# A change to a kernel

A Trainium2 kernel in raw Bass. Each change is traced through the code before it is run; then its result is given, and at the end why.

## The inputs

From the reference program:

~~~python
D_MODEL = 1024
BATCH = 1
SEQ = 512
DEPTH = 2
N_HEADS = 8
Q_LORA = 256
KV_LORA = 128
QK_NOPE = 64
QK_ROPE = 32
QK_DIM = QK_NOPE + QK_ROPE
V_DIM = 64
ATTN_WIDTH = N_HEADS * V_DIM
ROPE_THETA = 10000.0
Q_BLOCK = 128
D_SSM = 512
GROUP_CH = 16
N_GROUPS = D_SSM // GROUP_CH
STATE = 64
DT_MIN = 0.001
DT_MAX = 0.1
D_FF = ((8 * D_MODEL + 3 * 256 - 1) // (3 * 256)) * 256
IN_COLS = Q_LORA + KV_LORA + QK_ROPE + D_SSM + 2 * D_MODEL
EPS = 1e-6
kernel_name = "mla_s5_gated_hybrid_encoder"
_drawn_inputs = setup_inputs
def setup_inputs(seed: int = 0) -> dict:
    key = jax.random.key(seed)
    ks = jax.random.split(key, 32)
    def nrm(k, shape, fan_in):
        return jax.random.normal(k, shape, jnp.float32) * (fan_in ** -0.5)
    def gain(k, shape):
        return 1.0 + 0.02 * jax.random.normal(k, shape, jnp.float32)
    L = DEPTH
    n_idx = jnp.arange(STATE, dtype=jnp.float32)
    lam_re = -0.5 + 0.01 * jax.random.normal(ks[15], (L, 2, N_GROUPS, STATE), jnp.float32)
    lam_im = math.pi * n_idx + 0.01 * jax.random.normal(ks[16], (L, 2, N_GROUPS, STATE), jnp.float32)
    log_dt = jax.random.uniform(ks[17], (L, 2, N_GROUPS), jnp.float32,
                                minval=math.log(DT_MIN), maxval=math.log(DT_MAX))
    return {
        "x": jax.random.normal(ks[0], (BATCH, SEQ, D_MODEL), jnp.float32),
        "norm1_g": gain(ks[1], (L, D_MODEL)),
        "w_in": nrm(ks[2], (L, D_MODEL, IN_COLS), D_MODEL),
        "q_lat_g": gain(ks[3], (L, Q_LORA)),
        "w_uq": nrm(ks[4], (L, Q_LORA, N_HEADS * QK_DIM), Q_LORA),
        "kv_lat_g": gain(ks[5], (L, KV_LORA)),
        "w_uk": nrm(ks[6], (L, KV_LORA, N_HEADS * QK_NOPE), KV_LORA),
        "w_uv": nrm(ks[7], (L, KV_LORA, N_HEADS * V_DIM), KV_LORA),
        "q_norm_g": gain(ks[8], (L, QK_DIM)),
        "k_norm_g": gain(ks[9], (L, QK_DIM)),
        "w_attn_up": nrm(ks[10], (L, ATTN_WIDTH, D_MODEL), ATTN_WIDTH),
        "ssm_lam_re": lam_re,
        "ssm_lam_im": lam_im,
        "ssm_log_dt": log_dt,
        "ssm_b_re": nrm(ks[11], (L, 2, N_GROUPS, STATE, GROUP_CH), 2 * GROUP_CH),
        "ssm_b_im": nrm(ks[12], (L, 2, N_GROUPS, STATE, GROUP_CH), 2 * GROUP_CH),
        "ssm_c_re": nrm(ks[13], (L, 2, N_GROUPS, GROUP_CH, STATE), 2 * STATE),
        "ssm_c_im": nrm(ks[14], (L, 2, N_GROUPS, GROUP_CH, STATE), 2 * STATE),
        "ssm_d": jax.random.normal(ks[18], (L, D_SSM), jnp.float32),
        "w_glu": nrm(ks[19], (L, D_SSM, 2 * D_MODEL), D_SSM),
        "w_o": nrm(ks[20], (L, D_MODEL, D_MODEL), D_MODEL),
        "norm2_g": gain(ks[21], (L, D_MODEL)),
        "w_ffn_gate": nrm(ks[22], (L, D_MODEL, D_FF), D_MODEL),
        "w_ffn_up": nrm(ks[23], (L, D_MODEL, D_FF), D_MODEL),
        "w_ffn_down": nrm(ks[24], (L, D_FF, D_MODEL), D_FF),
    }
def setup_inputs(seed=0):
    import zlib
    import numpy as np
    out = dict(_drawn_inputs(seed))
    spreads = {}
    factors = {'norm1_g': 7.756,
     'q_lat_g': 8.0,
     'kv_lat_g': 8.0,
     'q_norm_g': 8.0,
     'k_norm_g': 8.0,
     'ssm_lam_re': 8.0,
     'ssm_b_re': 3.269,
     'ssm_b_im': 3.287,
     'ssm_c_re': 3.261,
     'ssm_c_im': 3.247,
     'norm2_g': 2.679}
    for name, (base, spread) in spreads.items():
        noise = np.random.default_rng([zlib.crc32(name.encode()), seed]).standard_normal(out[name].shape)
        drawn = base * np.exp(spread * noise) if base else spread * noise
        out[name] = jnp.asarray(drawn.astype(out[name].dtype))
    for name, factor in factors.items():
        out[name] = (out[name] * factor).astype(out[name].dtype)
    return out
~~~

## The kernel

This version passes the check below. Parts that the changes do not touch are left out, as marked.

~~~python
from contextlib import ExitStack
import numpy as np
import concourse.bass as bass
from concourse import mybir
ALU = mybir.AluOpType
ACT = mybir.ActivationFunctionType
AX = mybir.AxisListType
F32 = mybir.dt.float32
F32R = mybir.dt.float32r
P = 128
D_MODEL, SEQ, DEPTH = 1024, 512, 2
HEADS, QK, NOPE, ROPE, VD = 8, 96, 64, 32, 64
Q_LORA, KV_LORA = 256, 128
D_SSM, GCH, STATE = 512, 16, 64
D_FF = ((8 * D_MODEL + 3 * 256 - 1) // (3 * 256)) * 256
EPS = 1e-6
THETA = 10000.0
KT = D_MODEL // P
TT = SEQ // P
QC, LC = Q_LORA // P, (Q_LORA + KV_LORA) // P
LAT = Q_LORA + KV_LORA + ROPE
HALF = ROPE // 2
PAIRS = HEADS // 2
UNITS = 2 * TT
FB = D_FF // P
CHUNK = P // GCH
NCH = SEQ // CHUNK
BLOCKS = D_SSM // P
BG = P // GCH
PG = BG // 2
C8 = PG * 2
NPW = CHUNK + 1
KW = (2 * CHUNK - 1) * GCH
HC = D_MODEL // 2
S_U, S_LAT, S_GATE, S_ATT, S_UP, S_GLU, S_WO, S_FFN, S_DOWN = 0, 4, 8, 24, 28, 32, 40, 48, 92
SLABS = 116
RING = 4
STAGES = 2
AHEAD = 3
DOWN_SLABS = 12
C32 = BLOCKS * C8
PAR = 3 * C32 + 2 * C32 * GCH
DEEP = 3
QKV = 2 * (QK + NOPE + VD)
QKC = 2 * (QK + NOPE)
GCOLS = 2 * KT + LC
SM_SCALE = 1.0 / float(np.sqrt(QK))
MAGIC = 12582912.0
TWO_PI = 2 * np.pi
PI_A, PI_B = 6.28125, 0.00193500518798828125
PI_C = TWO_PI - PI_A - PI_B
PI_IN = 3.1415925
def build(nc, xT, stream, gcols, gqk, grows, dskip, params, cmat, rope, ident_in, out):
    with ExitStack() as ctx:
        def sem(name):
            return ctx.enter_context(nc.semaphore(name))
        def sb(name, shape, dt=F32):
            return ctx.enter_context(nc.sbuf_tensor(name, shape, dt))
        X = sb("X", [P, KT, SEQ])
# ... lines 60 to 71 left out
        SS = sb("SS", [P, SEQ])
        RS = sb("RS", [P, SEQ])
# ... lines 74 to 81 left out
        KD = sb("KD", [GCH, BG * GCH])
        KR = sb("KR", [P, TT, ROPE])
# ... lines 84 to 87 left out
        ARENA = 109 * 1024
        ctx.enter_context(nc.sbuf_tensor("arena", [P, ARENA // 4 + 8], F32))
        class Region:
            def __init__(self, at):
                self.at = at
            def take(self, name, shape, dt=F32):
                size = int(np.prod(shape[1:])) * 4
                size = (size + 31) // 32 * 32
                assert self.at + size <= ARENA, (name, self.at, size)
                t = nc.alloc_sbuf_tensor_at(name, shape, dt, offset=arena_at + self.at)
                self.at += size
                return t
        XGB = KT * SEQ * 4 * 2
# ... lines 101 to 113 left out
        LZ = r.take("LZ", [P, TT, LAT])
        U = r.take("U", [P, BG, NCH])
        Call = r.take("Call", [P, BLOCKS, 2, C8 * GCH])
        rot = r.take("rot", [P, 3, C32])
        pwc = r.take("pwc", [P, 2, C32, NPW])
        pwi = r.take("pwi", [P, 2, C32, CHUNK])
        BB = r.take("BB", [P, 2, C32, GCH])
        BBb = r.take("BBb", [P, 2, C8, GCH])
        tmpp = r.take("tmpp", [P, 2, C8 // 2, P])
        BPI = r.take("BPI", [P, 2, C8, P])
        work_at = r.at
        work = r.take("work", [P, 2, C8 * NPW * GCH])
        in_at = r.at
        InT = r.take("InT", [P, 2, C8, P])
        CP = r.take("CP", [P, 2, C8, NPW * GCH])
        TR = r.take("TR", [P, 2, C8, NCH])
        decay = r.take("decay", [P, C8, NCH])
        S = r.take("S", [P, 2, C8, NCH])
        Toep = r.take("Toep", [P, BG, P])
        Kf = Region(work_at).take("Kf", [GCH, BG, KW])
        r2 = Region(in_at)
        RV = r2.take("RV", [P, 2, C8 * NCH])
        RT = r2.take("RT", [P, 2, C8 * NCH])
# ... lines 137 to 142 left out
        uT = Region(r.at - BG * P * 4).take("uT", [P, CHUNK, NCH])
        r2 = Region(r.at - BG * P * 4 - C8 * NCH * 8 - C8 * NCH * 12)
        lsq = r2.take("lsq", [P, TT, LAT])
        ssm_end = r.at
# ... lines 147 to 151 left out
        QW = r.take("QW", [P, TT, 2, QK])
        KW_ = r.take("KW_", [P, TT, 2, QK])
# ... lines 154 to 177 left out
        u_scr = nc.dram_tensor("u_scr", [BLOCKS, CHUNK, P, NCH], F32).ap()
        y_scr = nc.dram_tensor("y_scr", [BLOCKS, P, SEQ], F32).ap()
        ps = ctx.enter_context(nc.psum_tensor("ps", [P, 8, SEQ], F32))
# ... lines 181 to 219 left out
        k_ready = sem("k_ready")
        toep_loaded = sem("toep_loaded")
        v_ps = sem("v_ps")
        s_ready = sem("s_ready")
        y_done = sem("y_done")
        y_copied = sem("y_copied")
        yt_ps = sem("yt_ps")
# ... lines 227 to 268 left out
        TURN = ((0, 0), (2, 1), (1, 6), (3, 7))
        block = ctx.enter_context(nc.Block())
        @block.sync
        def _(sp):
            for k in range(KT):
                sp.dma_start(X[:, k, :], xT[k]).then_inc(x_loaded, 16)
                if k < STAGES:
                    sp.dma_start(stage[:, k, :], stream[k]).then_inc(staged[k], 16)
            with sp.Fori(1, DEPTH * SLABS // STAGES) as i:
                for s in range(STAGES):
                    sp.wait_ge(wl_ready, STAGES * i + (s + 1 - STAGES))
# ... lines 280 to 285 left out
        def _(pool):
# ... lines 287 to 289 left out
            def remainder(n, s):
                pool.wait_ge(wh_ready, n + 1)
                pool.wait_ge(slab_done, n + 1)
                pool.tensor_tensor(wl[:, s, :], stage[:, s % STAGES, :], wh[:, s, :].bitcast(F32),
                                   ALU.subtract).then_inc(wl_ready, 1)
            with pool.Fori(0, DEPTH) as l:
                for n in range(S_GATE):
                    remainder(SLABS * l + n, n % RING)
                with pool.Fori(0, BLOCKS) as b:
                    for half in range(2):
                        if half == 0:
                            pool.wait_ge(pow_ready, l + 1)
                            pool.wait_ge(inT_ps, BLOCKS * l + b + 1)
                            pool.sem_inc(pool_entered, 1)
                        c0 = C8 // 2 * half
                        sh = [P, C8 // 2, CHUNK, GCH]
                        cols = bass.ds(C8 * b + c0, C8 // 2)
                        o = [BPI[:, r, c0:c0 + C8 // 2, :].rearrange("p c (s g) -> p c s g", g=GCH) for r in range(2)]
                        w = [pwi[:, r, cols, :][:, :, :, None].broadcast_to(sh) for r in range(2)]
                        a = [BB[:, r, cols, :][:, :, None, :].broadcast_to(sh) for r in range(2)]
                        t = [tmpp[:, r].rearrange("p c (s g) -> p c s g", g=GCH) for r in range(2)]
                        pool.tensor_tensor(o[0], a[0], w[0], ALU.mult)
# ... lines 312 to 322 left out
                def normed(n):
                    pool.wait_ge(qk_inv, n + 1)
                    pool.sem_inc(pool_entered, 1)
                    r2 = [ast[:, c, :].rearrange("p (t h) -> p t h", h=2) for c in range(2)]
                    pool.tensor_tensor(QW[:], qkv[:, :, 0:2 * QK].rearrange("p t (h q) -> p t h q", h=2),
                       r2[0][:, :, :, None].broadcast_to([P, TT, 2, QK]), ALU.mult)
                    pool.tensor_tensor(KW_[:, :, :, 0:NOPE], qkv[:, :, 2 * QK:QKC].rearrange("p t (h q) -> p t h q", h=2),
                       r2[1][:, :, :, None].broadcast_to([P, TT, 2, NOPE]), ALU.mult)
                    pool.tensor_tensor(KW_[:, :, :, NOPE:QK], KR[:, :, None, :].broadcast_to([P, TT, 2, ROPE]),
                       r2[1][:, :, :, None].broadcast_to([P, TT, 2, ROPE]), ALU.mult)
                    pool.drain()
                def rotated():
                    q1, q2 = QW[:, :, :, NOPE:NOPE + HALF], QW[:, :, :, NOPE + HALF:QK]
                    cs = [ctab[:, c, :, None, :].broadcast_to([P, TT, 2, HALF]) for c in range(4)]
                    for o, a, w in ((0, q1, cs[0]), (1, q2, cs[1]), (2, q2, cs[2]), (3, q1, cs[3])):
                        pool.tensor_tensor(rt[:, o], a, w, ALU.mult)
                    pool.drain()
                    pool.tensor_tensor(q1, rt[:, 0], rt[:, 1], ALU.subtract)
                    pool.tensor_tensor(q2, rt[:, 2], rt[:, 3], ALU.add)
                    pool.drain().then_inc(qk_ready, 1)
                def v_rest(n):
                    pool.wait_ge(vh_ready, n + 1)
                    pool.tensor_tensor(vl[:], qkv[:, :, QKC:QKV], vh[:].bitcast(F32), ALU.subtract).then_inc(v_ready, 1)
                normed(PAIRS * l)
                rotated()
                v_rest(PAIRS * l)
                with pool.Fori(0, PAIRS - 1) as hp:
                    normed(PAIRS * l + hp + 1)
                    rotated()
                    v_rest(PAIRS * l + hp + 1)
                with pool.Fori(0, (SLABS - S_UP) // RING) as i:
                    for s in range(RING):
                        remainder(SLABS * l + S_UP + RING * i + s, s)
        @block.scalar
        def _(act):
            def copy(o, i, **kw):
                return act.activation(o, i, ACT.Copy, **kw)
            def split(l, n, j):
                act.wait_ge(staged[j % STAGES], 16 * (SLABS // STAGES * l + 1) + 8 * (n - j % STAGES))
                act.wait_ge(slab_done, SLABS * l + n + 1)
                copy(wh[:, j, :], stage[:, j % STAGES, :]).then_inc(wh_ready, 1)
# ... lines 364 to 366 left out
            act.sem_inc(y_sent, 16)
            act.sem_inc(toep_loaded, 128)
            with act.Fori(0, DEPTH) as l:
                act.wait_ge(slab_done, RING + SLABS * l)
                act.dma_start(gcol[:], gcols[l]).then_inc(gain_loaded, 16)
# ... lines 372 to 420 left out
                act.wait_ge(u_sent, 64 * l + 64)
                with act.Fori(0, BLOCKS) as b:
                    act.dma_start(U[:].rearrange("p g k -> p (g k)"),
                                  u_scr[b].rearrange("s (c g) k -> (s c) (g k)", g=BG)).then_inc(u_loaded, 16)
# ... lines 425 to 430 left out
                    for j in range(4):
                        split(l, S_GATE + AHEAD + 4 * b + j, (AHEAD + j) % RING)
                        if j == 1:
# ... lines 434 to 440 left out
                            for s in range(CHUNK):
                                at = (CHUNK - 1 - s) * GCH
                                act.dma_start(Toep[s * GCH:(s + 1) * GCH, :, :], Kf[:, :, at:at + P])\
                                   .then_inc(toep_loaded, 16)
                        if j == 3:
                            act.wait_ge(y_done, BLOCKS * l + b + 2)
                            for gi in range(2):
                                last = copy(Yb[:].rearrange("k s (g c) -> k g s c", c=GCH)[:, gi::2, :, :],
# ... lines 449 to 462 left out
                def raw(n, t):
                    act.wait_ge(qkv_ps, TT * n + t + 1)
                    copy(qkv[:, t, :], ps[:, 6 + t % 2, 0:QKV]).then_inc(qkv_copied, 1)
                def squares(n):
                    act.wait_ge(qkv_copied, TT * n + TT)
                    act.activation(qks[:], qkv[:, :, 0:QKC], ACT.Square).then_inc(qk_sq, 1)
                def root(n):
                    act.wait_ge(qk_ss, n + 1)
                    act.activation(ast[:], ast[:], ACT.Sqrt, bias=eps[:], scale=1.0 / QK).then_inc(qk_rms, 1)
                def turned(n):
                    for i, (c, bank) in enumerate(TURN):
                        act.wait_ge(qkT_ps, 4 * n + i + 1)
                        copy(qkTh[:, c, :], ps[0:QK, bank, :], scale=gcol2[:, c // 2:c // 2 + 1]).then_inc(qkTh_ready, 1)
# ... lines 476 to 516 left out
                turned(PAIRS * l)
                with act.Fori(0, PAIRS - 1) as hp:
                    units(hp, False)
                units(PAIRS - 1, True)
                act.wait_ge(o_ready, PAIRS * l + PAIRS + 1)
                act.wait_ge(y_sent, 16 * (BLOCKS * l + BLOCKS + 1))
                act.dma_start(yT[:].rearrange("p b s k -> p b (s k)"),
                              y_scr.rearrange("b p n -> p b n")).then_inc(y_loaded, 16)
                for j in range(4):
# ... lines 526 to 530 left out
                    act.activation(gel[:, j % 2, :].rearrange("p (k s) -> p s k", s=CHUNK), yT[:, j, :, :],
                                   ACT.Gelu_apprx_tanh).then_inc(gelu_ready, 1)
                with act.Fori(0, KT // 4) as i:
                    for j in range(4):
                        m = 4 * i + j
# ... lines 536 to 538 left out
                        act.activation(sig[:, j % 2, :], ps[:, 5 + 2 * (j % 2), :], ACT.Sigmoid).then_inc(sig_ready, 1)
                with act.Fori(0, KT // 4) as i:
                    for j in range(4):
                        m = 4 * i + j
                        split(l, S_WO + AHEAD + m, (AHEAD + j) % RING)
                        act.wait_ge(xm_ready, KT * l + m + 5)
                        act.wait_ge(x2_ready, KT * l + m + 1)
                        copy(xg2h[:, m, :], X[:, m, :], scale=gcol[:, bass.ds(m + KT, 1)])
                        act.activation(sq[:, j % 2, :], X[:, m, :], ACT.Square).then_inc(x2h_ready, 1)
                act.wait_ge(stat_ready, 2 * l + 2)
                act.activation(RS[:], ps[:, 0, :], ACT.Sqrt, bias=eps[:], scale=1.0 / D_MODEL).then_inc(rms_ready, 1)
                with act.Fori(0, FB // 2) as i:
                    for j in range(4):
                        split(l, S_FFN + AHEAD + 4 * i + j, (AHEAD + j) % RING)
                        if j % 2:
# ... lines 554 to 557 left out
                            copy(hidh[:, 2 * i + b, :], hid[:, b, :]).then_inc(hidh_ready, 1)
                with act.Fori(0, 5) as i:
                    for j in range(4):
                        split(l, S_DOWN + AHEAD + 4 * i + j, (AHEAD + j) % RING)
                split(l, SLABS - 1, RING - 1)
        @block.vector
        def _(dve):
            tt, ts, stt, cp = dve.tensor_tensor, dve.tensor_scalar, dve.scalar_tensor_tensor, dve.tensor_copy
            MUL, ADD, SUB = ALU.mult, ALU.add, ALU.subtract
            def complex_product(o, a, b, t):
                tt(o[0], a[0], b[0], MUL)
                tt(o[1], a[0], b[1], MUL)
                tt(t[0], a[1], b[1], MUL)
                tt(t[1], a[1], b[0], MUL)
                dve.drain()
                tt(o[0], o[0], t[0], SUB)
                return tt(o[1], o[1], t[1], ADD)
            for s, n in ((gate_free, 2), (o_ready, 1), (up_free, 4), (mix_ready, 2), (xm_ready, 4), (x2_ready, 2), (ffn_free, 2)):
                dve.sem_inc(s, n)
            dve.wait_ge(x_loaded, 16 * KT)
            dve.sem_inc(x_ready, KT)
            with dve.Fori(0, DEPTH) as l:
                for k in range(KT):
                    dve.wait_ge(xh_ready, KT * l + k + 1)
                    stt(xgl[:, k, :], X[:, k, :], gcol[:, k:k + 1], xgh[:, k, :].bitcast(F32), MUL, SUB)
                    if k == 0:
                        cp(SS[:], sq[:, 0, :]).then_inc(xg_ready, 1)
                    else:
                        tt(SS[:], SS[:], sq[:, k % 2, :], ADD).then_inc(xg_ready, 1)
                    dve.drain()
                f = lambda i, n=1: small[:, i, :] if n == 1 else small[:, i:i + n, :]
                lre, lim = par[:, 0:C32], par[:, C32:2 * C32]
                Bv = par[:, 3 * C32:PAR].rearrange("p (r c g) -> p r c g", r=2, c=C32)
                dve.wait_ge(dt_ready, l + 1)
                tt(f(1), lre, f(0), MUL)
                tt(f(13), lim, f(0), MUL)
                dve.drain()
                ts(f(14), f(13), float(CHUNK), None, MUL)
                dve.drain()
                ts(f(15, 2), f(13, 2), 1.0 / TWO_PI, MAGIC, MUL, ADD)
                dve.drain()
                ts(f(15, 2), f(15, 2), MAGIC, None, SUB)
                dve.drain()
                for c in (PI_A, PI_B, PI_C):
                    stt(f(13, 2), f(15, 2), -c, f(13, 2), MUL, ADD)
                    dve.drain()
                ts(f(3, 2), f(13, 2), PI_IN, -PI_IN, ALU.min, ALU.max)
                dve.drain()
                ts(f(5, 2), f(3, 2), -1.0, None, MUL)
                dve.drain()
                tt(f(5, 2), f(5, 2), f(3, 2), ALU.min)
                dve.drain()
                ts(f(5, 2), f(5, 2), TWO_PI / 4, None, ADD).then_inc(ang_ready, 1)
                dve.wait_ge(rms_ready, 2 * l + 1)
                dve.reciprocal(RS[:], RS[:]).then_inc(rs_ready, 1)
                dve.drain()
                for j in range(4):
                    dve.wait_ge(slab_done, RING + SLABS * l + S_U + j + 1)
                    if j:
                        dve.wait_ge(u_sent, 64 * l + 16 * j)
                    tt(uT[:].rearrange("p s k -> p k s"), ps[:, j, :].rearrange("p (k s) -> p k s", s=CHUNK),
                       RS[:].rearrange("p (k s) -> p k s", s=CHUNK), MUL).then_inc(u_taken, 1)
                    if j == 1:
                        dve.wait_ge(rcol_ps, l + 1)
                        cp(rscol[:], ps[:, 5, 0::P]).then_inc(rcol_ready, 1)
                        dve.wait_ge(trig_ready, l + 1)
                        tt(f(17), f(7), f(11), MUL)
                        tt(f(18), f(7), f(9), MUL)
                        tt(f(20), lre, lre, MUL)
                        tt(f(21), lim, lim, MUL)
                        dve.drain()
                        ts(f(19), f(17), 1.0, None, SUB)
                        tt(f(20), f(20), f(21), ADD)
                        dve.drain()
                        dve.reciprocal(f(20), f(20))
                        tt(f(22), f(19), lre, MUL)
                        tt(f(23), f(18), lim, MUL)
                        tt(f(24), f(18), lre, MUL)
                        tt(f(25), f(19), lim, MUL)
                        dve.drain()
                        tt(f(22), f(22), f(23), ADD)
                        tt(f(24), f(24), f(25), SUB)
                        dve.memset(pwr[:, 0, :, 0], 1.0)
                        dve.memset(pwr[:, 1, :, 0], 0.0)
                        cp(pwr[:, :, :, 1], f(17, 2))
                        dve.drain()
                        tt(f(22), f(22), f(20), MUL)
                        tt(f(24), f(24), f(20), MUL)
                        for m in (1, 2, 4):
                            w = [pwr[:, r, :, m:m + 1].broadcast_to([P, C32, m]) for r in range(2)]
                            a = [pwr[:, r, :, 1:m + 1] for r in range(2)]
                            o = [pwr[:, r, :, m + 1:2 * m + 1] for r in range(2)]
                            t = [work[:, r, 0:C32 * m].rearrange("p (c m) -> p c m", m=m) for r in range(2)]
                            complex_product(o, a, w, t)
                            dve.drain()
                        w = [f(22 + 2 * r)[:, :, None].broadcast_to([P, C32, GCH]) for r in range(2)]
                        t = [work[:, r, 0:C32 * GCH].rearrange("p (c g) -> p c g", g=GCH) for r in range(2)]
                        complex_product([BB[:, 0], BB[:, 1]], [Bv[:, 0], Bv[:, 1]], w, t)
                        for r in range(2):
                            cp(pwi[:, r, 0::2, :], pwr[:, r, 0::2, CHUNK - 1::-1])
                            cp(pwi[:, r, 1::2, :], pwr[:, r, 1::2, 0:CHUNK])
                            cp(pwc[:, r, 0::2, :], pwr[:, r, 0::2, :])
                            last = cp(pwc[:, r, 1::2, :], pwr[:, r, 1::2, ::-1])
                        dve.drain().then_inc(pow_ready, 1)
                dve.wait_ge(lat_rms, l + 1)
                dve.reciprocal(lst[:], lst[:])
                kr = LZ[:, :, LC * P:LAT]
                tt(kr, kr, grow[:, 1:2, :].broadcast_to([P, TT, ROPE]), MUL)
                dve.drain()
                for t in range(TT):
                    ts(LZ[:, t, 0:Q_LORA], LZ[:, t, 0:Q_LORA], lst[:, 0, t:t + 1], None, MUL)
                    ts(LZ[:, t, Q_LORA:LC * P], LZ[:, t, Q_LORA:LC * P], lst[:, 1, t:t + 1], None, MUL)
                k1_, k2_ = LZ[:, :, LC * P:LC * P + HALF], LZ[:, :, LC * P + HALF:LAT]
                cos, sin = csb[:, 0, :, :], csb[:, 1, :, :]
                for o, a, b in ((0, k1_, cos), (1, k2_, sin), (2, k2_, cos), (3, k1_, sin)):
                    tt(krt[:, o, :, :], a, b, MUL)
                dve.drain()
                tt(KR[:, :, 0:HALF], krt[:, 0, :, :], krt[:, 1, :, :], SUB)
                tt(KR[:, :, HALF:ROPE], krt[:, 2, :, :], krt[:, 3, :, :], ADD)
                for o, trig, g in ((0, cos, 0), (1, sin, 1), (2, cos, 1), (3, sin, 0)):
                    tt(ctab[:, o, :, :], trig, grow[:, 0:1, g * HALF:(g + 1) * HALF].broadcast_to([P, TT, HALF]), MUL)
                dve.drain().then_inc(latn_ready, 1)
                def gate(b, j):
                    dve.wait_ge(slab_done, RING + SLABS * l + S_GATE + 4 * b + (j + 1))
                    tt(gates[:, 4 * b + j, :], ps[:, j % 2, :], RS[:], MUL).then_inc(gate_free, 1)
                with dve.Fori(0, BLOCKS) as b:
                    cols = bass.ds(C8 * b, C8)
                    cp(TR[:, 0, :, 0], rot[:, 2, cols])
                    cp(TR[:, 1, :, 0], rot[:, 1, cols])
                    cp(decay[:], rot[:, 0, cols][:, :, None].broadcast_to([P, C8, NCH]))
                    dve.drain()
                    dve.memset(decay[:, :, 0], 0.0)
                    m = 1
                    while m < NCH:
                        w = [TR[:, r, :, m - 1:m].broadcast_to([P, C8, m]) for r in range(2)]
                        a = [TR[:, r, :, 0:m] for r in range(2)]
                        o = [TR[:, r, :, m:2 * m] for r in range(2)]
                        t = [work[:, r, 0:C8 * m].rearrange("p (c m) -> p c m", m=m) for r in range(2)]
                        if m == 1:
                            dve.wait_ge(toep_loaded, 128 * (BLOCKS * l + b + 1))
                        complex_product(o, a, w, t)
                        dve.drain()
                        m *= 2
                    sh = [P, C8, NPW, GCH]
                    o = [CP[:, r].rearrange("p c (s g) -> p c s g", g=GCH) for r in range(2)]
                    w = [pwc[:, r, cols, :][:, :, :, None].broadcast_to(sh) for r in range(2)]
                    a = [Call[:, bass.ds(b, 1), r, :].rearrange("p o (c g) -> p (o c) g", g=GCH)[:, :, None, :]
                         .broadcast_to(sh) for r in range(2)]
                    t = [work[:, r, :].rearrange("p (c s g) -> p c s g", s=NPW, g=GCH) for r in range(2)]
                    tt(t[0], a[1], w[1], MUL)
                    tt(t[1], a[1], w[0], MUL)
                    dve.wait_ge(y_done, BLOCKS * l + b + 1)
                    tt(o[0], a[0], w[0], MUL)
                    tt(o[1], a[0], w[1], MUL)
                    cp(BBb[:], BB[:, :, cols, :])
                    dve.drain()
                    c0, c1 = (CP[:, r].rearrange("p c q -> p (c q)") for r in range(2))
                    tt(c0, c0, work[:, 0, :], SUB)
                    stt(c1, c1, -1.0, work[:, 1, :], MUL, SUB).then_inc(cp_ready, 1)
                    gate(b, 0)
                    dve.drain()
                    dve.wait_ge(v_ps, BLOCKS * l + b + 1)
                    T0, T1 = (TR[:, r].rearrange("p c k -> p (c k)") for r in range(2))
                    tt(RV[:, 0, :], ps[:, 2, :], T0, MUL)
                    tt(RV[:, 1, :], ps[:, 3, :], T0, MUL)
                    tt(RT[:, 0, :], ps[:, 3, :], T1, MUL)
                    tt(RT[:, 1, :], ps[:, 2, :], T1, MUL)
                    dve.drain()
                    tt(RV[:, 0, :], RV[:, 0, :], RT[:, 0, :], ADD)
                    tt(RV[:, 1, :], RV[:, 1, :], RT[:, 1, :], SUB)
                    dve.drain()
                    dec = decay[:].rearrange("p c k -> p (c k)")
                    for r in range(2):
                        dve.tensor_tensor_scan(RT[:, r, :], dec, RV[:, r, :], 0.0, MUL, ADD)
                    dve.memset(S[:, :, 0::2, 0], 0.0)
                    dve.memset(S[:, :, 1::2, NCH - 1], 0.0)
                    dve.drain()
                    tt(RV[:, 0, :], RT[:, 0, :], T0, MUL)
                    tt(RV[:, 1, :], RT[:, 1, :], T0, MUL)
                    dve.drain()
                    tt(RT[:, 0, :], RT[:, 0, :], T1, MUL)
                    tt(RT[:, 1, :], RT[:, 1, :], T1, MUL)
                    dve.drain()
                    for r, op in ((0, SUB), (1, ADD)):
                        a, b_ = (w.rearrange("p (c k) -> p c k", k=NCH) for w in (RV[:, r, :], RT[:, 1 - r, :]))
                        tt(S[:, r, 0::2, 1:NCH], a[:, 0::2, 0:NCH - 1], b_[:, 0::2, 0:NCH - 1], op)
                        last = tt(S[:, r, 1::2, 0:NCH - 1], a[:, 1::2, NCH - 2::-1], b_[:, 1::2, NCH - 2::-1], op)
                    last.then_inc(s_ready, 1)
                    dve.wait_ge(k_copied, BLOCKS * l + b + 1)
                    mid = (CHUNK - 1) * GCH
                    kd = KD[:].rearrange("p (g c) -> p g c", c=GCH)
                    tt(kd, ident[0:GCH, None, 0:GCH].broadcast_to([GCH, BG, GCH]),
                       dsk[:, bass.ds(BG * (BLOCKS * l + b), BG)][:, :, None].broadcast_to([GCH, BG, GCH]), MUL)
                    for gi in range(2):
                        kv = ps[0:GCH, 4 + 2 * gi:6 + 2 * gi, :].rearrange("p b (h c) -> p (b h) c", h=2)
                        tt(Kf[:, gi::2, mid:P], Kf[:, gi::2, mid:P], kv[:, :, 0:GCH], ADD)
                    dve.drain()
                    tt(Kf[:, :, mid:P], Kf[:, :, mid:P], kd, ADD).then_inc(k_ready, 1)
                    gate(b, 1)
                    gate(b, 2)
                    gate(b, 3)
                    dve.drain()
                dve.wait_ge(latTh_ready, l + 1)
                for c in range(LC):
                    last = stt(latTl[:, c, :], ps[:, 5 + c, :], gcol[:, 2 * KT + c:2 * KT + c + 1],
                               latTh[:, c, :].bitcast(F32), MUL, SUB)
                last.then_inc(latT_ready, 1)
                def sums(n):
                    dve.wait_ge(qk_sq, n + 1)
                    dve.tensor_reduce(ast[:, 0, :], qks[:, :, 0:2 * QK].rearrange("p t (h q) -> p t h q", h=2),
                                      AX.X, ADD)
                    dve.tensor_reduce(ast[:, 1, :], qks[:, :, 2 * QK:QKC].rearrange("p t (h q) -> p t h q", h=2),
                                      AX.X, ADD)
                    dve.drain()
                    k2 = ast[:, 1, :].rearrange("p (t h) -> p t h", h=2)
                    tt(k2, k2, kss[:, :, None].broadcast_to([P, TT, 2]), ADD).then_inc(qk_ss, 1)
                def inverse(n):
                    dve.wait_ge(qk_rms, n + 1)
                    dve.reciprocal(ast[:], ast[:]).then_inc(qk_inv, 1)
                def turned(n):
                    for i, (c, bank) in enumerate(TURN):
                        dve.wait_ge(qkTh_ready, 4 * n + (i + 1))
                        stt(qkTl[:, c, :], ps[0:QK, bank, :], gcol2[:, c // 2:c // 2 + 1],
                            qkTh[:, c, :].bitcast(F32), MUL, SUB).then_inc(qkT_ready, 1)
                def output(hp):
                    dve.wait_ge(oh_ready, PAIRS * l + hp + 1)
                    tt(oTl[0:VD, hp, :], ps[0:VD, 4, :], oTh[0:VD, hp, :].bitcast(F32), SUB)
                    tt(oTl[VD:P, hp, :], ps[VD:P, 5, :], oTh[VD:P, hp, :].bitcast(F32), SUB).then_inc(o_ready, 1)
                def units(hp, first=False, last=False):
                    n = PAIRS * l + hp
                    for u in range(UNITS + 2):
                        at = UNITS * n + u
                        if u < UNITS:
                            e = u % DEEP
                            dve.wait_ge(score_ps, at + 1)
                            dve.reduce_max(mxs[:, e:e + 1], ps[:, u % 2, :], AX.X)
                            dve.drain()
                            ts(nmx[:, e:e + 1], mxs[:, e:e + 1], -SM_SCALE, None, MUL).then_inc(max_ready, 1)
                        if 1 <= u <= UNITS:
                            e = (u - 1) % DEEP
                            dve.wait_ge(exp_ready, at)
                            dve.reciprocal(prc[:, e:e + 1], psm[:, e:e + 1])
                            dve.drain()
                            ts(prob[:, e, :], prob[:, e, :], prc[:, e:e + 1], None, MUL).then_inc(prob_ready, 1)
                        if u == 1 and not first:
                            output(hp - 1)
                        if u >= 2:
                            v = u - 2
                            o = (slice(None), v // 2 % 2, slice(None), slice(v % 2 * P, (v % 2 + 1) * P))
                            dve.wait_ge(pTh_ready, at - 1)
                            tt(pTl[o], ps[:, 2 + v % 2, :].rearrange("p (t q) -> p t q", q=P),
                               pTh[o].bitcast(F32), SUB).then_inc(pT_ready, 1)
                        if not last:
                            if u == 1 + TT:
                                sums(n + 1)
                            if u == 2 + TT:
                                inverse(n + 1)
                    if not last:
                        turned(n + 1)
                sums(PAIRS * l)
                inverse(PAIRS * l)
                turned(PAIRS * l)
                units(0, first=True)
                with dve.Fori(1, PAIRS - 1) as hp:
                    units(hp)
                units(PAIRS - 1, last=True)
                output(PAIRS - 1)
                dve.wait_ge(gate_done, 2 * KT * l + 2 * KT)
                for j in range(4):
                    dve.wait_ge(slab_done, RING + SLABS * l + S_UP + j + 1)
                    for c in range(2):
                        m = 2 * j + c
                        tt(gates[:, m, :], gates[:, m, :], ps[:, 2 * (j % 2) + c, :], MUL).then_inc(up_free, 1)
                    dve.wait_ge(gelu_ready, BLOCKS * l + j + 1)
                    cp(gyh[:, j, :], gel[:, j % 2, :])
                    dve.drain()
                    tt(gyl[:, j, :], gel[:, j % 2, :], gyh[:, j, :].bitcast(F32), SUB).then_inc(gy_ready, 1)
                with dve.Fori(0, KT // 4) as i:
                    for j in range(4):
                        m = 4 * i + j
                        mx = mix[:, j % 2, :]
                        dve.drain()
                        dve.wait_ge(sig_ready, KT * l + m + 1)
                        tt(mx, ps[:, 4 + 2 * (j % 2), :], sig[:, j % 2, :], MUL)
                        dve.drain()
                        tt(mx, mx, gates[:, KT + m, :], MUL)
                        dve.drain()
                        tt(mx, mx, gates[:, m, :], ADD)
                        dve.drain()
                        cp(mixh[:, m, :], mx)
                        dve.drain()
                        tt(mixl[:, m, :], mx, mixh[:, m, :].bitcast(F32), SUB).then_inc(mix_ready, 1)
                dve.memset(SS[:], 0.0)
                with dve.Fori(0, KT // 4) as i:
                    for j in range(4):
                        m = 4 * i + j
                        dve.wait_ge(slab_done, RING + SLABS * l + S_WO + 1 + m)
                        tt(X[:, m, :], X[:, m, :], ps[:, j, :], ADD).then_inc(xm_ready, 1)
                        dve.drain()
                        dve.wait_ge(x2h_ready, KT * l + m + 1)
                        stt(xg2l[:, m, :], X[:, m, :], gcol[:, bass.ds(m + KT, 1)], xg2h[:, m, :].bitcast(F32), MUL, SUB)
                        tt(SS[:], SS[:], sq[:, j % 2, :], ADD).then_inc(x2_ready, 1)
                dve.wait_ge(rms_ready, 2 * l + 2)
                dve.reciprocal(RS[:], RS[:]).then_inc(rs_ready, 1)
                dve.drain()
                with dve.Fori(0, FB // 2) as i:
                    for b in range(2):
                        at = FB * l + 2 * i + (b + 1)
                        dve.wait_ge(slab_done, RING + SLABS * l + S_FFN + 4 * i + (2 * b + 1))
                        tt(act1[:, b, :], ps[:, 4 + 2 * b, :], RS[:], MUL).then_inc(gn_ready, 1)
                        dve.wait_ge(slab_done, RING + SLABS * l + S_FFN + 4 * i + (2 * b + 2))
                        tt(act2[:], ps[:, 5 + 2 * b, :], RS[:], MUL).then_inc(ffn_free, 1)
                        dve.drain()
                        dve.wait_ge(silu_ready, at)
                        tt(hid[:, b, :], act1[:, b, :], act2[:], MUL).then_inc(hid_ready, 1)
                        dve.drain()
                        dve.wait_ge(hidh_ready, at)
                        tt(hidl[:, 2 * i + b, :], hid[:, b, :], hidh[:, 2 * i + b, :].bitcast(F32), SUB)\
                            .then_inc(hidl_ready, 1)
                for h in range(2):
                    dve.wait_ge(slab_done, RING + SLABS * l + S_DOWN + DOWN_SLABS * (h + 1))
                    for c in range(KT // 2):
                        m = KT // 2 * h + c
# ... lines 881 to 883 left out
        def _(pe):
            def products(o, wt, x, start, stop):
                pe.matmul(o, wt[0], x[0], start=start, stop=False)
                pe.matmul(o, wt[0], x[1], start=False, stop=False)
                return pe.matmul(o, wt[1], x[0], start=False, stop=stop)
            def weight(s, a, n):
                return wh[:, s, a:a + n], wl[:, s, a:a + n]
            def enter():
                pe.sem_inc(entered, 1)
            pe.sem_inc(slab_done, RING)
            pe.sem_inc(y_done, 1)
            pe.sem_inc(inT_ps, 1)
            pe.wait_ge(const_loaded, 48)
            pe.wait_ge(const_set, 1)
            with pe.Fori(0, DEPTH) as l:
                def ready(n):
                    pe.wait_ge(wl_ready, SLABS * l + n + 1)
                for j in range(4):
# ... lines 902 to 908 left out
                    if j == 0:
                        pe.matmul(ps[:, 4, :], ones[:], SS[:], start=True, stop=True).then_inc(stat_ready, 1)
                    if j == 1:
                        pe.wait_ge(rs_ready, 2 * l + 1)
# ... lines 913 to 927 left out
                enter()
                with pe.Fori(0, BLOCKS) as b:
                    nb = BLOCKS * l + b + 1
                    def gate(j):
                        ready(S_GATE + 4 * b + j)
                        pe.wait_ge(gate_free, 2 * KT * l + 4 * b + (j + 1))
                        for k in range(KT):
                            last = products(ps[:, j % 2, :], weight(j, k * P, P), (xgh[:, k, :], xgl[:, k, :]),
                                            k == 0, k == KT - 1)
                        last.then_inc(slab_done, 1)
                    pe.wait_ge(bpi_ready, 2 * nb)
                    for r in range(2):
                        for c in range(C8):
                            last = pe.transpose(ps[:, 4 + 2 * r + c // 4, (c % 4) * P:(c % 4 + 1) * P],
                                                BPI[:, r, c, :], ident[:])
# ... lines 943 to 947 left out
                    for q in range(PG):
                        for gi in range(2):
                            for d in range(2):
                                c = 2 * q + d
                                rhs = U[:, 2 * q + gi, ::-1] if d else U[:, 2 * q + gi, :]
                                for r in range(2):
                                    last = pe.matmul(ps[gi * STATE:(gi + 1) * STATE, 2 + r, c * NCH:(c + 1) * NCH],
                                                     InT[:, r, c, gi * STATE:(gi + 1) * STATE], rhs,
                                                     start=True, stop=True)
                    last.then_inc(v_ps, 1)
                    pe.wait_ge(cp_ready, nb)
# ... lines 959 to 970 left out
                    gate(2)
                    pe.wait_ge(toep_loaded, 128 * (nb + 1))
                    pe.wait_ge(s_ready, nb)
                    enter()
                    for gi in range(2):
                        h = slice(gi * STATE, (gi + 1) * STATE)
                        for q in range(PG):
                            o = ps[0:NCH, 2 + gi, q * P:(q + 1) * P]
                            pe.matmul(o, U[:, 2 * q + gi, :], Toep[:, 2 * q + gi, :], start=True, stop=False)
                            for d in range(2):
                                c = 2 * q + d
                                at = (1 - d) * GCH
                                for r in range(2):
                                    last = pe.matmul(o, S[h, r, c, :], CP[h, r, c, at:at + P], start=False,
                                                     stop=(d == 1 and r == 1))
                    last.then_inc(y_done, 1)
                    gate(3)
                    pe.wait_ge(y_copied, nb)
# ... lines 989 to 1002 left out
                def qkv_tile(hp, t):
# ... lines 1004 to 1014 left out
                    last = products(o[:, 2 * QK:QKV], (latTh[:, QC, tok], latTl[:, QC, tok]),
                                    [w[:, 4 * QK:4 * QK + 2 * P] for w in wp], True, True)
                    last.then_inc(qkv_ps, 1)
                def turn(n):
                    pe.wait_ge(qk_ready, n + 1)
                    pe.sem_inc(slab_done, 1)
                    for c, bank in TURN:
                        for t in range(TT):
                            last = pe.transpose(ps[0:QK, bank, t * P:(t + 1) * P], (QW, KW_)[c // 2][:, t, c % 2, :],
                                                ident[:])
                        last.then_inc(qkT_ps, 1)
                def units(hp, last_pair):
                    n = PAIRS * l + hp
                    for u in range(UNITS + 3):
                        at = UNITS * n + u
                        if u < UNITS:
# ... lines 1031 to 1035 left out
                            products(ps[:, u % 2, :], (qkTh[:, h, tok], qkTl[:, h, tok]),
                                     (qkTh[:, 2 + h, :], qkTl[:, 2 + h, :]), True, True).then_inc(score_ps, 1)
                        if not last_pair and 1 <= u <= TT:
                            if u == 1:
# ... lines 1040 to 1066 left out
                turn(PAIRS * l)
                with pe.Fori(0, PAIRS - 1) as hp:
                    units(hp, False)
                units(PAIRS - 1, True)
                pe.wait_ge(o_ready, PAIRS * l + PAIRS + 1)
                for j in range(4):
# ... lines 1073 to 1080 left out
                enter()
                with pe.Fori(0, KT // 4) as i:
                    for j in range(4):
                        ready(S_GLU + 4 * i + j)
# ... lines 1085 to 1091 left out
                enter()
                with pe.Fori(0, KT // 4) as i:
                    for j in range(4):
                        ready(S_WO + 4 * i + j)
# ... lines 1096 to 1100 left out
                pe.wait_ge(x2_ready, KT * l + KT + 2)
                pe.matmul(ps[:, 0, :], ones[:], SS[:], start=True, stop=True).then_inc(stat_ready, 1)
                with pe.Fori(0, FB // 2) as i:
                    for j in range(4):
                        ready(S_FFN + 4 * i + j)
# ... lines 1106 to 1125 left out
def lay_out(x, norm1_g, w_in, q_lat_g, w_uq, kv_lat_g, w_uk, w_uv, q_norm_g, k_norm_g,
            w_attn_up, ssm_lam_re, ssm_lam_im, ssm_log_dt, ssm_b_re, ssm_b_im, ssm_c_re,
            ssm_c_im, ssm_d, w_glu, w_o, norm2_g, w_ffn_gate, w_ffn_up, w_ffn_down):
    L = DEPTH
    def cols(w, n):
        _, k, m = w.shape
        return w.reshape(L, k // P, P, m // n, n).transpose(0, 3, 2, 1, 4)
    stream = np.zeros((L, SLABS, P, 1024), np.float32)
    def put(at, n, parts, col=0):
        parts = parts.reshape(L, n, P, -1)
        stream[:, at:at + n, :, col:col + parts.shape[-1]] = parts
    w_u = w_in[:, :, LAT:LAT + D_SSM].reshape(L, D_MODEL, BLOCKS, BG, GCH).transpose(0, 1, 2, 4, 3)
    put(S_U, 4, cols(w_u.reshape(L, D_MODEL, D_SSM), P))
    put(S_LAT, 4, w_in[:, :, :LAT].reshape(L, 4, 2, P, LAT).transpose(0, 1, 3, 2, 4))
    put(S_GATE, 2 * KT, cols(w_in[:, :, LAT + D_SSM:], P))
    put(S_ATT, PAIRS, cols(w_uq, 2 * QK))
    put(S_ATT, PAIRS, cols(w_uk, P), 4 * QK)
    put(S_ATT, PAIRS, cols(w_uv, P), 4 * QK + P)
    put(S_UP, 4, cols(w_attn_up, 2 * P))
    glu = np.concatenate([cols(w_glu[:, :, :D_MODEL], P), cols(w_glu[:, :, D_MODEL:], P)], -1)
    put(S_GLU, KT, glu)
    put(S_WO, KT, cols(w_o, P))
    put(S_FFN, 2 * FB, np.stack([cols(w_ffn_gate, P), cols(w_ffn_up, P)], 2))
    down = w_ffn_down.reshape(L, FB, P, 2, HC).transpose(0, 3, 2, 1, 4)
    for h in range(2):
# ... lines 1151 to 1154 left out
    def column(g):
        return g.reshape(L, -1, P).transpose(0, 2, 1)
# ... lines 1157 to 1161 left out
    def state(a):
        a = a.reshape((L, 2, BLOCKS, PG, 2, STATE, -1))
        return a.transpose(0, 4, 5, 2, 3, 1, 6).reshape(L, P, BLOCKS, -1)
# ... lines 1165 to 1176 left out
def kernel(**inputs):
    import concourse.bacc as bacc
    from concourse.bass_utils import run_bass_kernel_spmd
    data = lay_out(**{k: np.asarray(v) for k, v in inputs.items()})
    nc = bacc.Bacc("TRN2", target_bir_lowering=False, num_devices=1)
    arrays, args = {}, []
    for name, a in data.items():
        a = np.ascontiguousarray(a)
        arrays[f"in_{name}"] = a
        args.append(nc.dram_tensor(f"in_{name}", a.shape, mybir.dt.from_np(a.dtype), kind="ExternalInput").ap())
    args.append(nc.dram_tensor("out_x", (KT, P, SEQ), F32, kind="ExternalOutput").ap())
# ... lines 1188 to 1191 left out
~~~

## The check

Each version is built for the chip and then run in the instruction-level simulator with its race detector on. The run must end, and the outputs must be finite and agree with the reference within bounds. A version can fail by a data race, a semaphore race, a deadlock, NaN or inf, wrong values, a read of memory that it has not written, or a refusal by the build. The simulator fills memory that was never written with NaN and refuses most reads of bytes that still belong to an earlier tile.

## Change 1, to the kernel above

~~~diff
--- before.py
+++ after.py
@@ -680,7 +680,7 @@
                 def gate(b, j):
                     dve.wait_ge(slab_done, RING + SLABS * l + S_GATE + 4 * b + (j + 1))
                     tt(gates[:, 4 * b + j, :], ps[:, j % 2, :], RS[:], MUL).then_inc(gate_free, 1)
-                with dve.Fori(0, BLOCKS) as b:
+                def turns(b):
                     cols = bass.ds(C8 * b, C8)
                     cp(TR[:, 0, :, 0], rot[:, 2, cols])
                     cp(TR[:, 1, :, 0], rot[:, 1, cols])
@@ -692,12 +692,13 @@
                         w = [TR[:, r, :, m - 1:m].broadcast_to([P, C8, m]) for r in range(2)]
                         a = [TR[:, r, :, 0:m] for r in range(2)]
                         o = [TR[:, r, :, m:2 * m] for r in range(2)]
-                        t = [work[:, r, 0:C8 * m].rearrange("p (c m) -> p c m", m=m) for r in range(2)]
-                        if m == 1:
-                            dve.wait_ge(toep_loaded, 128 * (BLOCKS * l + b + 1))
+                        t = [RT[:, r, 0:C8 * m].rearrange("p (c m) -> p c m", m=m) for r in range(2)]
                         complex_product(o, a, w, t)
                         dve.drain()
                         m *= 2
+                def matrices(b):
+                    cols = bass.ds(C8 * b, C8)
+                    dve.wait_ge(toep_loaded, 128 * (BLOCKS * l + b + 1))
                     sh = [P, C8, NPW, GCH]
                     o = [CP[:, r].rearrange("p c (s g) -> p c s g", g=GCH) for r in range(2)]
                     w = [pwc[:, r, cols, :][:, :, :, None].broadcast_to(sh) for r in range(2)]
@@ -714,6 +715,7 @@
                     c0, c1 = (CP[:, r].rearrange("p c q -> p (c q)") for r in range(2))
                     tt(c0, c0, work[:, 0, :], SUB)
                     stt(c1, c1, -1.0, work[:, 1, :], MUL, SUB).then_inc(cp_ready, 1)
+                def s5(b, more):
                     gate(b, 0)
                     dve.drain()
                     dve.wait_ge(v_ps, BLOCKS * l + b + 1)
@@ -753,10 +755,20 @@
                         tt(Kf[:, gi::2, mid:P], Kf[:, gi::2, mid:P], kv[:, :, 0:GCH], ADD)
                     dve.drain()
                     tt(Kf[:, :, mid:P], Kf[:, :, mid:P], kd, ADD).then_inc(k_ready, 1)
+                    if more:
+                        turns(b + 1)
                     gate(b, 1)
                     gate(b, 2)
+                    if more:
+                        matrices(b + 1)
                     gate(b, 3)
                     dve.drain()
+                dve.wait_ge(y_done, BLOCKS * l + 1)
+                turns(0)
+                matrices(0)
+                with dve.Fori(0, BLOCKS - 1) as b:
+                    s5(b, True)
+                s5(BLOCKS - 1, False)
                 dve.wait_ge(latTh_ready, l + 1)
                 for c in range(LC):
                     last = stt(latTl[:, c, :], ps[:, 5 + c, :], gcol[:, 2 * KT + c:2 * KT + c + 1],
~~~

### Trace

1. The diff in order.
   - The header `with dve.Fori(0, BLOCKS) as b:` becomes `def turns(b)`, which writes TR and decay.
   - In `turns`, the scratch `t` moves from `work` to `RT[:, r, 0:C8 * m]`, and the `toep_loaded` wait leaves the `m == 1` trip.
   - New `def matrices(b)` recomputes `cols`, waits on `toep_loaded`, then uses work, CP and BBb, waits on y_done and increments cp_ready.
   - New `def s5(b, more)` holds the gates, scan, S and Kf.
   - `turns(b + 1)` goes before `gate(b, 1)`, and `matrices(b + 1)` goes between gates 2 and 3.
   - After the definitions come `dve.wait_ge(y_done, BLOCKS * l + 1)`, `turns(0)`, `matrices(0)`, a loop over three blocks with `more=True`, and `s5(BLOCKS - 1, False)`.

2. Sizes. PG = 4, C8 = 8, NCH = 64, BLOCKS = 4. RT is [P, 2, 512]. The scratch slices are 8·m for m = 1, 2, 4, 8, 16, 32, so at most 256 columns; each is written by the product before it is read. The rotation ends at column 63. Block indices passed are 0, then 1, 2, 3 from `b + 1`, and `cols` reaches 32 = C32. Every operand is F32 in SBUF, with 128 partitions starting at 0. This closes.

3. Does the new order deadlock? Take l = 0, b = 0.
   - `matrices(1)` waits for toep_loaded 128·2 = 256. ACT pre-adds 128 and sends eight DMAs of 16 at j == 1.
   - ACT reaches j == 1 through `split` of slab S_GATE+3+1 = 12, which needs slab_done 13. With the starting 4, that is nine slabs, gate slab 0 included. `gate(0, 0)` and k_ready precede on DVE.
   - y_done must reach 2. PE issues y after its `gate(2)`, which needs gate_free 3: the starting 2 plus `gate(0, 0)`. It also needs s_ready 1, already given.
   - DVE's `gate(0, 2)` needs only PE's gate 2. PE's `gate(3)` needs gate_free 4, given by `gate(0, 1)`, ahead of `matrices(1)`.
   No printed wait forms a cycle. At b = 2 the same counts shift by 4 gates and 1 y_done, and the peeled last block asks for no new matrices.

4. Could `matrices(b + 1)` overwrite what PE or the DMAs still read? CP and BBb are written after `dve.wait_ge(y_done, BLOCKS * l + b + 1)`, called with b+1, hence after block b's last y matmul. BBb's readers come earlier on PE, where matmuls complete in program order. `work` shares bytes with Kf through `Region(work_at)`; its first writes follow the toep_loaded wait, which covers block b's Kf reads. DVE's own Kf additions are drained at the end of the rotation. ACT's next Kf copy presumably follows cp_ready, although lines 434 to 440 and 959 to 970 are left out. Nothing printed breaks here.

5. Do TR and decay survive until their last use? In `s5(b)`, T1 is last read in `tt(RT[:, 0, :], RT[:, 0, :], T1, MUL)` and its pair, and T0 in the two products into RV before them; each pair is followed by `dve.drain()`. decay is last read by the scans, also drained. S is built from RV and RT, and the drain before `tt(Kf[:, :, mid:P], ..., kd, ADD)` completes those reads. So `turns(b + 1)` may overwrite TR, decay and RT as far as DVE itself is concerned. Within `turns`, `complex_product` drains before combining and each trip ends in a drain. Before the next `s5` reads TR there are also a gate and a drain.

6. RT had been used only after v_ps; who else owns its bytes? `InT = r.take("InT", [P, 2, C8, P])` starts at in_at and takes 2·8·128·4 = 8192 bytes. `r2 = Region(in_at)` puts RV at bytes 0 to 4095 and RT at 4096 to 8191. RT therefore coincides exactly with `InT[:, 1]`, the imaginary plane of the transposed input matrices that PE reads as `InT[:, r, c, ...]` for v.
   Question: is each `turns` call ordered with InT's writer and with that read?

7. Calls inside the loop. `turns(b + 1)` runs after `dve.wait_ge(v_ps, ...)` of block b, so PE has finished reading block b's InT. The next InT is filled from PE's transposes of block b+1, issued after PE's `gate(3)`. That gate waits gate_free 2·KT·l + 4b + 4; the starting 2 means 4b+2 DVE gates, so `gate(b, 1)` has completed. `turns(b + 1)` stands before `gate(b, 1)` and ends drained. For b = 0 the number is 4: gates (0,0) and (0,1). For b = 2 it is 12, reached at (2,1). These calls are ordered on both sides.

8. The call before the loop, `turns(0)` at l = 0. Its only new guard is y_done ≥ 1, already met by `pe.sem_inc(y_done, 1)`. DVE gave pow_ready long before, at j == 1 of the U stage. From then on:
   - Pool waits `pow_ready` 1 and `inT_ps` 1 (pre-added), and builds BPI for block 0.
   - PE waits `bpi_ready` 2 and transposes BPI into banks 4 to 7.
   - the InT fill follows from those banks, and PE's v matmuls read InT with v_ps as their increment.
   DVE meanwhile performs the U tiles j = 2, 3, the latent scaling, the rotary work and latn_ready, then `turns(0)`.
   PE's early gates supply no link either: gate_free starts at 2, so block 0's `gate(0)` asks for 1 and needs no DVE work after `turns(0)`. v_ps is awaited only later, in `s5(0)`.

9. Could a left-out line supply the order? The InT fill (425 to 430) and PE lines 943 to 947 are unseen. After `turns(0)` begins, DVE's first increment is cp_ready, at the end of `matrices(0)`. PE awaits it after v in the printed text: `last.then_inc(v_ps, 1)` and then `pe.wait_ge(cp_ready, nb)`. Neither latn_ready nor anything earlier can cover `turns(0)`, since it precedes it. In the other direction, the DVE waits before `turns(0)` are all printed: slab_done, u_sent, lat_rms and y_done 1. None names the InT fill or v_ps. The former scratch, `work`, did not share bytes with InT, so this overlap is new.

10. Second layer. At l = 1 the guard is y_done ≥ 5, block 3 of layer 0. That covers the previous layer's reads, but again not block 0's new InT: Pool's pow_ready 2 is already up, and the same two streams meet.

11. Consequence. DVE's products into `RT[:, r, 0:8m]` and the fill of `InT[:, 1]`, or PE's reads of it, touch the same bytes unordered. If DVE lands last, v is wrong; if the fill lands between product and combination, TR is wrong. Both would be finite numbers, but the unordered accesses come first and do not depend on the interleaving.

12. Weighing. Ring counts, gate counts, CP, work and the in-loop RT use hold. The fault forecast first is the pre-loop `turns(0)` scratch over InT's second plane, a data race in SBUF in layer 0. Doubt rests only on the left-out fill lines; a wait there on cp_ready would order the accesses, but would conflict with the wait's printed place after v. The forecast is a data race.

Verdict before the run: it fails with a data race (chance of passing: 8 in 100).

### Result

The version failed with a data race.

~~~text
RaceCondition: Single-core race (core 0)
WRITE(RT_76) without proper synchronization with prior op READ(InT_68) which is PE instruction #239, but this WRITE is only synchronized with PE instructions through #197.
Prior Instruction I-3266 :  PE Matmult out=[dt.float32@ps_set+1536:[[4096, 64], [1, 64]]] in=[dt.float32@U_58_set:[[512, 128], [1, 64]], dt.float32@InT_68_set+1024:[[2048, 128], [1, 64]]] start_tensor_calc=True stop_tensor_calc=True tile_size=(128, 64) tile_position=(0, 0) 
Current Instruction I-1754 : DVE TensorTensor out=[dt.float32@RT_76_set:[[1024, 128], [1, 8]]] in=[dt.float32@TR_70_set+512:[[1024, 128], [64, 8]], dt.float32@TR_70_set+512:[[1024, 128], [64, 8]]] op=AluOpType.mult 
~~~

## Trying a fix

Steps 6 and 8 found it: RT_76 is written while PE #239 reads `InT_68_set+1024`, plane 1, in block 0's v; `y_done` covers PE only through #197. The repair needs `v_ps` for block 0 before `turns(0)`; in-loop calls already follow their own block's `v_ps`.

~~~diff
--- before.py
+++ after.py
@@ -764,5 +764,5 @@
                     gate(b, 3)
                     dve.drain()
-                dve.wait_ge(y_done, BLOCKS * l + 1)
+                dve.wait_ge(v_ps, BLOCKS * l + 1)
                 turns(0)
                 matrices(0)
~~~

The count BLOCKS * l + 1 is block 0's v in each layer, so both the InT fill and its reads precede the scratch. `matrices(0)` keeps its own `y_done` wait. The new risk is a deadlock, but the message shows a block 0 v matmul running before `turns(0)`, and the printed `cp_ready` wait stands after v. Layer 1 has gate_free 18 against 17. A hidden race in the moved `matrices` remains the main doubt. Chance of passing: 88 in 100.

The patched version passed the check.

The run confirms that waiting on `v_ps` removes the race without deadlock; the patched version was not run on a chip. It cures the fault, giving up the overlap of each layer's first rotation and `matrices(0)` with block 0's v. Scratch outside `InT` for `turns(0)` would also avoid this overlap. "`y_done` covers PE only through #197" is false: PE's initial increment meets it. The message names neither block nor call; both were read from the code, and the pass, with only the wait before `turns(0)` changed, bears them out.

## Why change 1 failed

The scratch of `turns(0)` shares the bytes of `InT[:, 1]`, so it must either follow block 0's v reads or end before block 0's fill of `InT`; the `y_done` wait gave neither order. Before the change the scratch was `work`, outside `InT`, and `RT` was first written after `v_ps`. A chip could be harmed (not run): the Trainium skill's architecture page calls unsynced concurrent access to the same memory a real hazard between independent engines.

The trace in hindsight. The forecast was right. Steps 6, 8 and 9 decided it: the shared plane, the pre-met guard and v placed before `cp_ready`.

Step 3 is false in "At b = 2 the same counts shift by 4 gates and 1 y_done": from b = 0 the shift is 8 gates and 2, giving `gate_free` 11 and `y_done` 4. Step 9's list "slab_done, u_sent, lat_rms and y_done 1" is incomplete: `x_loaded`, `xh_ready`, `dt_ready`, `rms_ready`, `rcol_ps` and `trig_ready` are also awaited. Step 11's "If DVE lands last, v is wrong" is too broad: a write that lands after PE's reads leaves v right. Step 12's "would conflict with the wait's printed place after v" is false: a `cp_ready` wait at the fill would only have made PE's later wait redundant, so that doubt was open until the run.

Step 4 rested partly on left-out lines ("presumably"). The failing run settles the doubt about an unseen order between the v read and `turns(0)`; the race on the fill was not reported. The patched version's pass shows that v waits for nothing that DVE supplies after `turns(0)` starts.

To carry over. When scratch moves to another buffer that overlays an operand of another engine, compute the byte overlap and check every call site, the one before the loop included, for an order that puts the scratch after the last read of the operand's present value and before its next write. A wait that an increment made in advance already meets gives no such order.
